# A change to a kernel

A Trainium2 kernel in raw Bass. Each change is traced through the code before it is run; then its result is given, and at the end why.

## The inputs

From the reference program:

~~~python
D_MODEL = 1024
BATCH = 1
SEQ = 512
DEPTH = 2
DEC_BATCH = 8
DEC_SEQ = 4
PAST_LEN = 2048
PAGE_SIZE = 128
N_EVEN = (DEPTH + 1) // 2
N_ODD = DEPTH // 2
CONV_K = 3
EPS = 1e-6
A_WIDTH = D_MODEL // 2
B_HEADS = 8
B_KV_HEADS = 2
B_GROUP = B_HEADS // B_KV_HEADS
B_HEAD_DIM = (D_MODEL // 2) // B_HEADS
WINDOW = 128
AB_SPLITS = [A_WIDTH, 2 * A_WIDTH, 3 * A_WIDTH, 3 * A_WIDTH + B_HEADS * B_HEAD_DIM,
             3 * A_WIDTH + (B_HEADS + B_KV_HEADS) * B_HEAD_DIM]
D_IN_AB = 3 * A_WIDTH + (B_HEADS + 2 * B_KV_HEADS) * B_HEAD_DIM
D_MIX_AB = A_WIDTH + B_HEADS * B_HEAD_DIM
C_HEADS = 8
C_DK = 128
C_DV = D_MODEL // C_HEADS
C_DK_T = C_HEADS * C_DK
C_DV_T = C_HEADS * C_DV
D_IN_C = 2 * C_DK_T + 2 * C_DV_T
HGRN_CHUNK = 64
D_FF = ((8 * D_MODEL // 3 + 255) // 256) * 256
kernel_name = 'hybrid_shortconv_swa_hgrn2_convffn_step'
_drawn_inputs = setup_inputs
def setup_inputs(seed: int = 0) -> dict:
    key = jax.random.key(seed)
    ks = jax.random.split(key, 24)
    f32 = jnp.float32
    def nrm(k, shape, scale=1.0):
        return scale * jax.random.normal(k, shape, f32)
    win_buf = min(WINDOW, PAST_LEN)
    return {
        'x_prompt': nrm(ks[0], (BATCH, SEQ, D_MODEL)),
        'x_sample': nrm(ks[1], (DEC_BATCH, DEC_SEQ, D_MODEL)),
        'state_conv_a': nrm(ks[2], (N_EVEN, DEC_BATCH, CONV_K - 1, A_WIDTH)),
        'cache_swa_k': nrm(ks[3], (N_EVEN, DEC_BATCH, win_buf, B_KV_HEADS, B_HEAD_DIM)),
        'cache_swa_v': nrm(ks[4], (N_EVEN, DEC_BATCH, win_buf, B_KV_HEADS, B_HEAD_DIM)),
        'state_hgrn': nrm(ks[5], (N_ODD, DEC_BATCH, C_HEADS, C_DK, C_DV), 0.3),
        'state_ffn_conv': nrm(ks[6], (DEPTH, DEC_BATCH, CONV_K - 1, D_FF), 0.5),
        'norm_mix_pre': 1.0 + nrm(ks[7], (DEPTH, D_MODEL), 0.02),
        'norm_mix_post': 1.0 + nrm(ks[8], (DEPTH, D_MODEL), 0.02),
        'norm_ffn_pre': 1.0 + nrm(ks[9], (DEPTH, D_MODEL), 0.02),
        'norm_ffn_post': 1.0 + nrm(ks[10], (DEPTH, D_MODEL), 0.02),
        'w_in_ab': nrm(ks[11], (N_EVEN, D_MODEL, D_IN_AB), D_MODEL ** -0.5),
        'conv_a_w': nrm(ks[12], (N_EVEN, CONV_K, A_WIDTH), CONV_K ** -0.5),
        'attn_sinks': nrm(ks[13], (N_EVEN, B_HEADS)),
        'w_out_ab': nrm(ks[14], (N_EVEN, D_MIX_AB, D_MODEL), D_MIX_AB ** -0.5),
        'w_in_c': nrm(ks[15], (N_ODD, D_MODEL, D_IN_C), D_MODEL ** -0.5),
        'hgrn_lb_logits': nrm(ks[16], (DEPTH, C_DK_T)),
        'hgrn_norm_g': 1.0 + nrm(ks[17], (N_ODD, C_DV), 0.02),
        'w_out_c': nrm(ks[18], (N_ODD, C_DV_T, D_MODEL), C_DV_T ** -0.5),
        'w_ffn_up': nrm(ks[19], (DEPTH, D_MODEL, 2 * D_FF), D_MODEL ** -0.5),
        'ffn_conv_w': nrm(ks[20], (DEPTH, CONV_K, D_FF), CONV_K ** -0.5),
        'w_ffn_down': nrm(ks[21], (DEPTH, D_FF, D_MODEL), D_FF ** -0.5),
    }
def setup_inputs(seed=0):
    import zlib
    import numpy as np
    out = dict(_drawn_inputs(seed))
    spreads = {}
    factors = {'norm_ffn_post': 2.914, 'hgrn_norm_g': 5.283}
    for name, (base, spread) in spreads.items():
        noise = np.random.default_rng([zlib.crc32(name.encode()), seed]).standard_normal(out[name].shape)
        drawn = base * np.exp(spread * noise) if base else spread * noise
        out[name] = __import__('jax').numpy.asarray(drawn.astype(out[name].dtype))
    for name, factor in factors.items():
        out[name] = (out[name] * factor).astype(out[name].dtype)
    return out
~~~

## The kernel

This version passes the check below. Parts that the changes do not touch are left out, as marked.

~~~python
from contextlib import ExitStack
import numpy as np
import concourse.bass as bass
from concourse import mybir
F32 = mybir.dt.float32
F32R = mybir.dt.float32r
I32 = mybir.dt.int32
ALU = mybir.AluOpType
ACT = mybir.ActivationFunctionType
AX_X = mybir.AxisListType.X
P = 128
D = 1024
TP, NB, TS = 512, 8, 4
T = TP + NB * TS
H = T // 2
KD = D // P
A_W = 512
CA = A_W // P
WIN = 128
NBLK = TP // WIN
HD = 64
GRP = 4
# ... lines 23 to 31 left out
NEG = -1e30
PHASES = [("in_ab", 18, 8), ("out_ab", 8, 8), ("up0", 2 * KF, 8), ("down0", 2 * KD, KFH),
          ("in_c", 4 * HEADS, 8), ("out_c", 8, 8), ("up1", 2 * KF, 8), ("down1", 2 * KD, KFH)]
UNIT0, TILE0, _n, _t = {}, {}, 0, 0
for _name, _units, _kt in PHASES:
    UNIT0[_name], TILE0[_name] = _n, _t
# ... lines 38 to 48 left out
MIX_PRE, MIX_POST, FFN_PRE, FFN_POST = range(4)
def gain_col(kind, layer):
    return V_GAIN + (kind * 2 + layer) * KD
# ... lines 52 to 54 left out
    first = (kt + 1) // 2
    return n, h, (0, first)[h], (first, kt - first)[h]
HALF = (KFH + 1) // 2 * P
class Steps:
    def __init__(self, sem):
        self.sem, self.n = sem, 0
    def mark(self, ins):
        ins.then_inc(self.sem, 1)
        self.n = self.n + 1
    def wait(self, eng):
        eng.wait_ge(self.sem, self.n)
# ... lines 66 to 70 left out
    bias = np.where(ok[:, None], -slopes[None, :, None] * dist[:, None], NEG).astype(np.float32)
# ... lines 72 to 90 left out
def build(nc, dram):
    ctx = ExitStack()
    def sb(name, shape, dt=F32, at=ctx):
        return at.enter_context(nc.sbuf_tensor(name, shape, dt))
    def bank(name):
        return ctx.enter_context(nc.psum_tensor(name, [P, 512], F32))
    def sem(name):
        return ctx.enter_context(nc.semaphore(name))
    with ctx:
        x = sb("x", [P, KD, T])
        rstd = sb("rstd", [P, T])
        S = [sb(f"scratch{i}", [P, T]) for i in range(4)]
        vec = sb("vec", [P, NV])
        lb = sb("lb", [P, 8, HEADS])
        eps = sb("eps", [P, 1])
        arrival = sb("arrival", [P, 6])
        ones = sb("ones", [P, P])
# ... lines 108 to 119 left out
        with ExitStack() as at:
            mix = sb("mix", [P, KD, T], F32, at)
            over = sb("mix_rest", [P, KD, T], F32, at)
            with ExitStack() as a:
                y_hi = sb("y_hi", [P, KD, T], F32R, a)
                y_lo = sb("y_lo", [P, KD, T], F32R, a)
                with ExitStack() as b:
# ... lines 127 to 134 left out
                    bias = sb("bias", [P, 8, 2 * WIN], F32, b)
# ... lines 136 to 143 left out
                with ExitStack() as b:
# ... lines 145 to 148 left out
                    AT = sb("AT", [P, TP], F32, b)
# ... lines 150 to 165 left out
        acc = [ctx.enter_context(nc.psum_tensor(f"acc{i}", [P, 2, 512], F32)) for i in range(2)]
        A = [bank(f"aux{i}") for i in range(4)]
        raw_ready = [sem(f"raw_ready{i}") for i in range(4)]
        hi_ready = sem("hi_ready")
        lo_ready = sem("lo_ready")
        half_done = sem("half_done")
        evac = sem("evac")
        x_in = [sem(f"x_in{k}") for k in range(KD)]
        const_in = sem("const_in")
        const_a = sem("const_a")
        const_c = sem("const_c")
# ... lines 177 to 182 stand in the diff
        h_ready = sem("h_ready")
# ... lines 184 to 190 stand in the diff
        tap_ready = sem("tap_ready")
        conv_done = sem("conv_done")
        act_done = sem("act_done")
        gate_ready = sem("gate_ready")
        g_hi_ready = sem("g_hi_ready")
        g_ready = sem("g_ready")
        act_step, dve_step, pool_step = sem("act_step"), sem("dve_step"), sem("pool_step")
        qbd_ready, kc_ready = sem("qbd_ready"), sem("kc_ready")
        vT_done, vT_copied = sem("vT_done"), sem("vT_copied")
        s_done, s_biased, p_exp, p_sum, p_ready = [sem(n) for n in
                                                   ("s_done", "s_biased", "p_exp", "p_sum", "p_ready")]
        pT_done, pT_copied, o_done, yb_hi, yb_lo = [sem(n) for n in
# ... lines 203 to 210 left out
        def tile(name, i):
            return TILE0[name] + i + 1
        def tok2(ap):
            return ap.rearrange("p (a b) -> p a b", a=2)
        def sample(ap, n=TS):
            return ap.rearrange("p (b t) -> p b t", b=NB)
        acc_v = [a[:, :, 0:H] for a in acc]
        block = ctx.enter_context(nc.Block())
        @block.sync
        def _(sp_q):
# ... lines 221 to 227 left out
            def unit(name, u, i):
                n, kt_ = UNIT0[name] + u, half_of(2 * UNIT0[name])[3] + half_of(2 * UNIT0[name] + 1)[3]
                if not isinstance(i, int) or n + 4 * i >= 4:
                    sp_q.wait_ge(lo_ready, 2 * (n + 4 * i) - 6)
                src = dram["w_" + name]
                sp_q.dma_start(raw[n % 4][:, 0:kt_ * P], src[u + 4 * i, :, :]
                               ).then_inc(raw_ready[n % 4], 16)
            for name, units, kt_ in PHASES:
                if name == "in_ab":
                    for u in range(units):
                        unit(name, u, 0)
                        if u == 3:
                            sp_q.dma_start(kc[:, :, 0:WIN], dram["kcT"]).then_inc(const_a, 16)
                            sp_q.dma_start(vc[:], dram["vc"].rearrange("b k f -> k b f")).then_inc(const_a, 16)
                            sp_q.dma_start(bias[:], dram["c_bias"]).then_inc(const_a, 16)
                            sp_q.dma_start(bias_s[:], dram["c_bias_s"]).then_inc(const_a, 16)
                    continue
# ... lines 245 to 250 stand in the diff
                n, half_, _, kts = half_of(m + off if isinstance(off, int) else m)
                slot = n % 2
                pe.wait_ge(lo_ready, m + 1 + off)
                for k in range(kts):
                    cols = slice(half_ * HALF + k * P, half_ * HALF + (k + 1) * P)
                    kk_ = kt_base + k
                    if tile_waits is not None:
                        pe.wait_ge(*tile_waits(kk_))
                    passes = [(w_hi, moving[0]), (w_hi, moving[1]), (w_lo, moving[0])]
                    for q, (w, mv) in enumerate(passes):
                        for t in range(2):
                            mm = pe.matmul(acc[out][:, t, 0:H], w[slot][:, cols], mv[:, kk_, t * H:(t + 1) * H],
# ... lines 263 to 272 stand in the diff
            def values_transposed(part):
                if part == 0:
                    pe.wait_ge(evac, tile("in_ab", 5))
                    for n in range(NBLK):
                        mm = pe.transpose(A[2][:, n * P:(n + 1) * P], v_sb[:, n * P:(n + 1) * P], ident[:])
                else:
# ... lines 279 to 281 left out
                    for b in range(4):
                        c = TP + (b0 + b) * TS
                        mm = pe.transpose(A[4 - part][0:TS, b * P:(b + 1) * P], v_sb[:, c:c + TS], ident[:])
                mm.then_inc(vT_done, 1)
            def sample_scores():
# ... lines 287 to 289 left out
                for b in range(NB):
                    r = 32 * (b % 4)
                    mm = pe.matmul(A[b // 4][r:r + 32, 0:WIN + TS], qbd[:, b, :], kc[:, b, :], start=True, stop=True)
                mm.then_inc(s_done, 1)
            def sample_probs_transposed():
                pe.wait_ge(p_ready, 1)
                pe.wait_ge(vT_copied, 3)
                for c in range(2):
                    pe.transpose(A[2][:, c * P:(c + 1) * P], pr_s[:, c, 0:WIN], ident[:])
                    mm = pe.transpose(A[3][0:TS, c * P:(c + 1) * P], pr_s[:, c, WIN:WIN + TS], ident[:])
                mm.then_inc(pT_done, 1)
            def sample_out():
                pe.wait_ge(pT_copied, 2)
                for b in range(NB):
                    r = 32 * (b % 4)
                    pe.matmul(A[2][:, 32 * b:32 * b + 32], vc[:, b, :], pT_s[:, b // 4, r:r + 32], start=True, stop=False)
                    mm = pe.matmul(A[2][:, 32 * b:32 * b + 32], vnew[:, b, :], pT_n[:, b // 4, r:r + 32],
                                   start=False, stop=True)
                mm.then_inc(o_done, 1)
            def scores(s):
# ... lines 310 to 313 left out
                for j in range(GRP):
                    mm = pe.matmul(A[j // 2][:, (j % 2) * 256 + lo_k:(j % 2) * 256 + 256],
# ... lines 316 to 318 left out
            def probs_transposed(s):
# ... lines 320 to 323 left out
                for c in range(1 if s < 2 else 0, 2):
                    for j in range(GRP):
                        mm = pe.transpose(A[2 + c][:, j * P:(j + 1) * P], pr[s % 2][:, j, c * WIN:(c + 1) * WIN], ident[:])
                mm.then_inc(pT_done, 1)
            def attention_out(s):
                n, g = divmod(s, 2)
                pe.wait_ge(pT_copied, 2 * s + 4)
                first = 1 if n == 0 else 0
                for c in range(first, 2):
                    mm = pe.matmul(A[2][64 * g:64 * g + 64, :], vtok[:, n - 1 + c, 64 * g:64 * g + 64], pT[:, c, :],
                                   start=c == first, stop=c == 1)
                mm.then_inc(o_done, 1)
# ... lines 336 to 343 left out
            pe.wait_ge(const_in, 64)
            for u in range(18):
                if u >= 2:
                    pe.wait_ge(evac, u - 1)
# ... lines 348 to 354 stand in the diff
            def out_phase(name, moving, norm, ready):
                for i in range(2):
                    for u in range(4):
                        tile = 4 * i + u
                        pe.wait_ge(evac, TILE0[name] + tile - 1)
                        for e in range(2):
                            m = 2 * (UNIT0[name] + tile) + e
                            half(m, 0, u % 2, moving, 4 * e, e == 0, e == 1, ready if tile == 0 else None)
                stats(norm)
            def yb_ready(k):
                return (g_ready, k + 1) if k < CA else (yb_lo, 9)
            out_phase("out_ab", (y_hi, y_lo), 1, yb_ready)
            def ffn(layer):
                name = f"up{layer}"
                norm = 2 + 4 * layer
                def up(i, peeled_first):
                    for u in range(4):
                        pe.wait_ge(evac, TILE0[name] + u - 1 + 4 * i)
# ... lines 373 to 379 stand in the diff
                    up(i, False)
                name = f"down{layer}"
                def down(i, peeled_first):
                    for tile in range(2):
                        pe.wait_ge(evac, TILE0[name] + tile - 1 + 2 * i)
                        for r in range(2):
                            if peeled_first and tile == 0:
                                pe.wait_ge(g_ready, CA + KF * layer + (KFH, KF)[r])
                            for e in range(2):
                                half(2 * (UNIT0[name] + 2 * tile + r) + e, 8 * i, tile, (g_hi, g_lo),
                                     KFH * r + 6 * e, r == 0 and e == 0, r == 1 and e == 1)
                down(0, True)
                with pe.Fori(1, KD // 2) as i:
                    down(i, False)
                stats(norm + 1)
            ffn(0)
            def levels(hd, which):
                b = (1, 2, 3, 0, 1)[which]
                lhs, rhs = (E2, E1) if which == 0 else (lev[which - 1], lev[which - 1])
                for c in range(NCH):
                    cs = slice(c * CH, (c + 1) * CH)
                    mm = pe.matmul(A[b][:, cs], lhs[:, cs], rhs[:, cs], start=True, stop=True)
                mm.then_inc(C["al_done"], 1)
            def hgrn_tick(t, prev, cur):
                if prev is not None:
# ... lines 405 to 423 left out
                    if t == 3:
# ... lines 425 to 427 left out
                        for c in range(NCH):
                            cs = slice(c * CH, (c + 1) * CH)
                            mm = pe.matmul(A[3][:, cs], vt[:, c, :], AT[:, cs], start=True, stop=c == 0)
                            if c:
                                mm = pe.matmul(A[3][:, cs], Sst[:, c - 1, :], qG[:, cs], start=False, stop=True)
                        pe.matmul(A[2][:, 0:NB * TS], vt_s[:], AT_s[:], start=True, stop=False,
                                  skip_group_check=True)
                        for b in range(NB):
                            mm = pe.matmul(A[2][:, b * TS:(b + 1) * TS], S0[:, b, :], qG[:, TP + b * TS:TP + (b + 1) * TS],
# ... lines 437 to 443 left out
                if cur is not None:
# ... lines 445 to 457 left out
                    if t == 7:
# ... lines 459 to 461 left out
                        for c in range(NCH):
                            mm = pe.matmul(A[2][:, c * P:(c + 1) * P], kt[:, c, :], vt[:, c, :], start=True, stop=True)
                        mm.then_inc(C["u_done"], 1)
                        pe.wait_ge(C["vbd_ready"], cur + 1)
                        pe.matmul(A[3][:, :], kt_s[:], vbd[:, 0:4, :], start=True, stop=True
                                  ).then_inc(C["us_done"], 1)
            def head(hd, prev, first):
                for u in range(4):
                    pe.wait_ge(evac, TILE0["in_c"] + u - 1 + 4 * hd)
# ... lines 471 to 477 stand in the diff
            with pe.Fori(1, HEADS) as hd:
                head(hd, hd - 1, False)
            for t in range(5):
# ... lines 481 to 486 left out
        def _(act):
            step = Steps(act_step)
            def split(m, off):
                s = m + off if isinstance(off, int) else m
# ... lines 491 to 493 left out
                if h_ == 0:
                    act.wait_ge(raw_ready[n % 4], 16 * ((m // 2) // 4 + 1) + (off * 2))
                if not isinstance(off, int) or s >= 4:
# ... lines 497 to 520 stand in the diff
            for k in range(KD):
                act.wait_ge(x_in[k], 16)
                act.activation(h_hi[:, k, :], x[:, k, :], ACT.Copy, scale=vec[:, gain_col(MIX_PRE, 0) + k:
                                                                          gain_col(MIX_PRE, 0) + k + 1]
# ... lines 525 to 531 stand in the diff
                    for c in range(2):
                        act.activation(pr_s[:, c, :], pr_s[:, c, :], ACT.Exp, bias=sm_s[:, 0, c:c + 1],
                                       accum_out=sm_s[:, 1, c:c + 1])
                    act.activation(sm_s[:, 3, :], sm_s[:, 2, :], ACT.Exp).then_inc(p_exp, 1)
                    return
                w = slice(WIN, 2 * WIN) if s < 2 else slice(0, 2 * WIN)
                z = sm[:, s % 2]
                for j in range(GRP):
                    act.activation(pr[s % 2][:, j, w], pr[s % 2][:, j, w], ACT.Exp, bias=z[:, 0, j:j + 1],
                                   accum_out=z[:, 1, j:j + 1])
                act.activation(z[:, 3, :], z[:, 2, :], ACT.Exp).then_inc(p_exp, 1)
# ... lines 543 to 555 left out
            def attention_hi(s):
                act.wait_ge(o_done, s + 2)
                if s < 0:
                    for g in range(2):
                        r = slice(64 * g, 64 * g + 64)
                        src = A[2][r, 0:256].rearrange("p (b c) -> p b c", b=NB)[:, :, 16 * g:16 * g + 16]
# ... lines 562 to 582 left out
            for m in range(36):
# ... lines 584 to 591 left out
                if m >= 12 and r == 5:
                    act.wait_ge(evac, tile("in_ab", 8 + 3 * c))
# ... lines 594 to 596 left out
                if m == 12:
                    act.wait_ge(evac, tile("in_ab", 4))
                    act.dma_start(dram["o_kp"], k_sb[:, TP - WIN:TP]).then_inc(stored, 16)
                    act.wait_ge(kc_ready, 1)
                    act.wait_ge(const_a, 64)
                    act.dma_start(dram["o_ks"], kc[:, :, TS:TS + WIN]).then_inc(stored, 16)
                    act.wait_ge(vT_copied, 3)
                    act.dma_start(dram["o_vp"], vtok[:, NBLK - 1, :]).then_inc(stored, 16)
                    act.dma_start(dram["o_vs"][:, 0:WIN - TS, :].rearrange("b k f -> k b f"), vc[TS:WIN, :, :]
                                  ).then_inc(stored, 16)
# ... lines 607 to 614 stand in the diff
                        split(2 * (UNIT0[name] + k) + e + 4, 0)
                    out_tile(tile(name, k), norm, k, k % 2)
            def boundary(post, pre_kind, layer):
                norm_root(post, S[3])
                if post == 3:
                    for to, name in ((masks, "c_masks"), (mask_s, "c_mask_s"), (own, "c_own"), (keep, "c_keep")):
                        act.dma_start(to[:], dram[name]).then_inc(const_c, 16)
                    act.dma_start(S0[:], dram["state0"][0, :, :, :]).then_inc(state0_in, 16)
                pre = (post + 1) // 2
                if pre == 4:
                    return
                with act.Fori(0, KD // 2) as i:
                    normed(pre, gain_col(pre_kind, layer), i)
# ... lines 628 to 630 left out
            def ffn(layer):
                name = f"up{layer}"
                def up(i, s_off, first=False):
                    for u in range(2):
                        pair = CA + KF * layer + u + 2 * i
                        for t in range(4):
# ... lines 637 to 647 left out
                            if t == 3:
                                act.wait_ge(evac, tile(name, 2 * u + 1) + 4 * i)
                                act.copy(g_hi[:, u + 2 * i, :], S[3][:]).then_inc(g_hi_ready, 1)
                up(0, 0, True)
                act.preload_act_table_set("gelu_apprx_tanh_and_others")
                with act.Fori(1, KF // 2 - 1) as i:
                    up(i, 0)
                up(KF // 2 - 1, 8 * (KF // 2 - 1))
                name = f"down{layer}"
                def down(i, s_off):
                    for e in range(2):
                        for t in range(4):
                            split(2 * UNIT0[name] + 4 * e + t + 4 + s_off, 8 * i if s_off == 0 else 0)
# ... lines 661 to 668 stand in the diff
            act.activation(lb[:, 1:3, :], lb[:, 1:3, :], ACT.Exp).then_inc(C["lb_done"], 1)
            STEPS_C = 6
            def hgrn_tick(t, prev, cur):
                if prev is not None:
                    if t == 0:
                        act.wait_ge(C["gn_ready"], prev + 1)
                        step.mark(act.activation(sg[:], sg[:], ACT.Exp, scale=-1.0))
                        step.wait(act)
                        step.mark(act.activation(sg[:], sg[:], ACT.Ln, bias=1.0))
                        step.wait(act)
                        act.activation(sg[:], sg[:], ACT.Exp, scale=-1.0).then_inc(C["sg_ready"], 1)
                    if t == 1:
                        act.wait_ge(C["snew_ready"], 2 * prev + 2)
                        act.dma_start(dram["o_ss"][prev, :, :, :], Snew[:]).then_inc(state_out, 16)
                        act.dma_start(dram["o_sp"][prev, :, :], Sst[:, NCH - 1, :]).then_inc(state_out, 16)
# ... lines 684 to 690 left out
                    if t == 4:
                        act.wait_ge(C["ostat_done"], prev + 1)
                        for z in range(2):
                            step.mark(act.activation(S[3][:, z * H:(z + 1) * H], A[z][:, 0:H], ACT.Ln, bias=eps[:],
                                                       scale=1.0 / P))
# ... lines 696 to 754 left out
        def _(dve):
# ... lines 756 to 765 left out
            def col(c, k):
                return vec[:, c + k:c + k + 1] if isinstance(k, int) else vec[:, bass.ds(k + c, 1)]
# ... lines 768 to 840 left out
            def attention_lo(s):
                dve.wait_ge(yb_hi, s + 2)
                if s < 0:
                    for g in range(2):
                        r = slice(64 * g, 64 * g + 64)
                        src = A[2][r, 0:256].rearrange("p (b c) -> p b c", b=NB)[:, :, 16 * g:16 * g + 16]
                        src = src.rearrange("p b (j t) -> p b j t", j=GRP)
                        hi, lo = [y[r, CA:KD, TP:T].rearrange("p j (b t) -> p b j t", b=NB) for y in (y_hi, y_lo)]
# ... lines 849 to 860 left out
            lower_bounds_a()
            for m in range(36):
                split(m + 4, 0)
                u = m // 2
# ... lines 865 to 871 stand in the diff
                        dve.scalar_tensor_tensor(tok2(q_sb[:, u, :]), src, HD ** -0.5, r2, ALU.mult, ALU.mult
                                                 ).then_inc(evac, 1)
                    elif u < 6:
                        dve.tensor_tensor(tok2((k_sb, v_sb)[u - 4][:]), src, r2, ALU.mult).then_inc(evac, 1)
                    elif r == 0:
                        if c:
                            dve.wait_ge(g_ready, c)
                        dve.tensor_tensor(tok2(S[0][:]), src, r2, ALU.mult).then_inc(evac, 1)
                    elif r == 1:
                        dve.wait_ge(gate_ready, 2 * c + 1)
                        dve.tensor_tensor(tok2(S[3][:]), src, tok2(S[0][:]), ALU.mult).then_inc(evac, 1)
                    else:
                        dve.wait_ge(gate_ready, 2 * c + 2)
                        dve.tensor_tensor(tok2(S[0][:]), src, tok2(S[1][:]), ALU.mult).then_inc(evac, 1)
# ... lines 886 to 894 left out
            def out_tile(u_done, out, k):
                dve.wait_ge(half_done, u_done)
                dve.tensor_copy(tok2(mix[:, k, :]), acc_v[out]).then_inc(evac, 1)
            def out_phase(name):
                for k in range(KD):
                    for e in range(2):
# ... lines 901 to 919 stand in the diff
                name = f"up{layer}"
                def up(i, s_off, first=False):
                    for u in range(2):
                        j = u + 2 * i
                        pair = CA + KF * layer + j
                        w = V_CONVF + layer * 3 * KF
                        for t in range(4):
                            split(2 * UNIT0[name] + 4 * u + t + 4 + s_off, 8 * i if s_off == 0 else 0)
# ... lines 928 to 934 stand in the diff
                                conv(S[0], col(w, j), col(w + KF, j), pair, pair)
                            if t == 3:
                                dve.wait_ge(half_done, 2 * UNIT0[name] + 4 * u + 4 + 8 * i)
                                dve.wait_ge(gate_ready, pair + CA + 1)
                                dve.tensor_tensor(tok2(S[3][:]), acc_v[1], tok2(S[2][:]), ALU.mult).then_inc(evac, 1)
# ... lines 940 to 942 left out
                base = step.n
                up(0, 0, True)
                per = step.n - base
                base = step.n
# ... lines 947 to 982 left out
            def hgrn_tick(t, prev, cur):
# ... lines 984 to 1007 left out
                                          ).then_inc(C["oy_lo"], 1)
                if cur is None:
                    return
# ... lines 1011 to 1017 stand in the diff
                    dve.wait_ge(evac, tile("in_c", 0) + 4 * cur)
                    dve.tensor_scalar(S[0][:], S[0][:], -80.0, None, ALU.max).then_inc(C["fl_ready"], 1)
                if t == 2:
                    dve.wait_ge(C["sig_ready"], cur + 1)
                    one_lb = lb[:, 7, cur:cur + 1] if isinstance(cur, int) else lb[:, 7, bass.ds(cur, 1)]
                    low = lb[:, 6, cur:cur + 1] if isinstance(cur, int) else lb[:, 6, bass.ds(cur, 1)]
                    dve.scalar_tensor_tensor(kk[:], S[0][:], one_lb, S[1][:], ALU.mult, ALU.mult)
                    step.mark(dve.tensor_scalar(S[1][:], S[1][:], one_lb, low, ALU.mult, ALU.add))
                    step.wait(dve)
                    dve.tensor_scalar(S[1][:], S[1][:], F_FLOOR, None, ALU.max).then_inc(C["ff_ready"], 1)
                    dve.wait_ge(C["lf_ready"], cur + 1)
                    dve.tensor_tensor_scan(G[:], keep[:], S[1][:], 0.0, ALU.mult, ALU.add).then_inc(C["G_ready"], 1)
                if t == 3:
                    dve.tensor_tensor(tok2(qn[:]), src, r2, ALU.mult).then_inc(evac, 1)
# ... lines 1032 to 1088 left out
            base, STEPS_C = step.n, 4
# ... lines 1090 to 1094 left out
            assert step.n == base + STEPS_C * (HEADS - 1), step.n - base
# ... lines 1096 to 1099 left out
            ffn(1)
        @block.gpsimd
        def _(pool):
            pool.memset(ones[:], 1.0).then_inc(set_up, 1)
# ... lines 1104 to 1125 stand in the diff
                    pool.wait_ge(conv_done, count)
                step.mark(pool.tensor_copy(sp[:, :, 0:2], state()))
                step.mark(pool.tensor_copy(sp[:, :, 2:2 + TS], sample(src[:, TP:T])))
# ... lines 1129 to 1135 stand in the diff
            pool.wait_ge(set_up, 3)
            for g in range(2):
                r = slice(64 * g, 64 * g + 64)
                if g:
# ... lines 1140 to 1142 left out
            pool.wait_ge(evac, tile("in_ab", 4))
# ... lines 1144 to 1158 left out
            for m in range(12, 36):
                c, r = divmod(m - 12, 6)
                if r == 1:
                    pool.wait_ge(evac, tile("in_ab", 6 + 3 * c))
                    pool.tensor_tensor(S[0][:], S[0][:], rstd[:], ALU.mult).then_inc(gate_ready, 1)
                if r == 3:
                    conv_side(S[3], lambda: st_a[:, c, :, :], lambda: tail_a[:, c, :], c, tile("in_ab", 7 + 3 * c))
                if r == 4:
                    pool.wait_ge(conv_done, c + 1)
# ... lines 1168 to 1177 stand in the diff
                    step.n = base + 3 * j
                    pair = CA + KF * layer + j
                    conv_side(S[0], lambda: st_f[:, layer, j, :, :], lambda: tail_f[:, layer, j, :], pair,
                              tile(f"up{layer}", 0) + 2 * j)
                    pool.wait_ge(act_done, KF * layer + j + 1)
# ... lines 1183 to 1193 stand in the diff
                    pool.wait_ge(C["sg_ready"], prev + 1)
                    pool.tensor_tensor(sg[:], sg[:], gn[:], ALU.mult).then_inc(C["gs_ready"], 1)
                if cur is not None:
                    pool.wait_ge(C["kd_exp"], cur + 1)
                    pool.tensor_tensor(kd[:], kd[:], kk[:], ALU.mult).then_inc(C["kd_ready"], 1)
                if prev is not None:
# ... lines 1200 to 1202 left out
                if cur is not None:
# ... lines 1204 to 1223 left out
            pool.wait_ge(half_done, 2 * UNIT0["in_c"])
            pool.memset(AT[:], 0.0).then_inc(set_up, 1)
            pool.memset(AT_s[:], 0.0).then_inc(set_up, 1)
            hgrn(None, 0)
            with pool.Fori(1, HEADS) as hd:
                hgrn(hd - 1, hd)
# ... lines 1230 to 1239 stand in the diff
            pool.dma_start(dram["o_ca"], tail_a[:]).then_inc(stored_late, 16)
# ... lines 1241 to 1251 stand in the diff
    f = {k: np.asarray(v) for k, v in a.items()}
    xt = np.concatenate([f["x_prompt"][0], f["x_sample"].reshape(NB * TS, D)], 0).T
    def units(w, cols, kt=8):
        out = []
        for r0, c in cols:
            blk = w[r0:r0 + kt * P, c] if isinstance(c, np.ndarray) else w[r0:r0 + kt * P, c:c + P]
# ... lines 1258 to 1274 left out
    def cols(v):
# ... lines 1276 to 1292 left out
def kernel(**inputs):
# ... lines 1294 to 1296 left out
    arrays, dram = {}, {}
    for name, a in {**_layouts(inputs), **shape_tables()}.items():
        a = np.ascontiguousarray(a)
        arrays["in_" + name] = a
        dram[name] = nc.dram_tensor("in_" + name, a.shape, mybir.dt.from_np(a.dtype), kind="ExternalInput").ap()
    for name, shape in _OUTS.items():
        dram[name] = nc.dram_tensor(name, shape, F32, kind="ExternalOutput").ap()
# ... lines 1304 to 1316 left out
~~~

## The check

Each version is built for the chip and then run in the instruction-level simulator with its race detector on. The run must end, and the outputs must be finite and agree with the reference within bounds. A version can fail by a data race, a semaphore race, a deadlock, NaN or inf, wrong values, a read of memory that it has not written, or a refusal by the build. The simulator fills memory that was never written with NaN and refuses most reads of bytes that still belong to an earlier tile. The race detector takes semaphore waits and drains, with what follows from them, as order. Queue order serves between TensorE's matmuls and transposes, except in the row-tile case below; on another engine it does not order a compute instruction's write after an earlier compute instruction's read, whatever the distance. It also counts as data races, when nothing orders them, two engines on one PSUM bank and 32-partition quadrant, reads included; two matmuls from different row tiles of one tiling mode into one bank and quadrant; and two Pool instructions in which different Q7 cores both read or both write the same 16 partitions, the cores being counted from each operand's start partition. A wait on an engine's compute instruction covers its earlier compute instructions. Most reads of SBUF or PSUM bytes last written under another tensor's name are refused, padding included.

## Change 1, to the kernel above

~~~diff
--- before.py
+++ after.py
@@ -177,6 +177,7 @@
         state0_in = sem("state0_in")
         stored = sem("stored")
         stored_late = sem("stored_late")
+        x_out = sem("x_out")
         state_out = sem("state_out")
         set_up = sem("set_up")
         h_hi_ready = sem("h_hi_ready")
@@ -184,7 +185,7 @@
         x_new = sem("x_new")
         sq_ready = sem("sq_ready")
         sq_added = sem("sq_added")
-        ssq_clear = sem("ssq_clear")
+        mix_scaled = sem("mix_scaled")
         stat_done = sem("stat_done")
         rstd_ready = sem("rstd_ready")
         sp_ready = sem("sp_ready")
@@ -245,6 +246,10 @@
                 with sp_q.Fori(0, units // 4) as i:
                     for u in range(4):
                         unit(name, u, i)
+            for k in range(KD):
+                sp_q.wait_ge(x_new, 3 * KD + k + 1)
+                sp_q.dma_start(dram["o_x"][:, k, :], x[:, k, :]).then_inc(x_out, 16)
+            sp_q.wait_ge(x_out, 16 * KD)
         @block.tensor
         def _(pe):
             def half(m, off, out, moving, kt_base, start, stop, tile_waits=None):
@@ -263,10 +268,13 @@
                                            start=start and k == 0 and q == 0, stop=stop and k == kts - 1 and q == 2)
                 mm.then_inc(half_done, 1)
             def stats(norm):
-                pe.wait_ge(sq_added, KD * (norm + 1))
-                for t in range(2):
-                    mm = pe.matmul(A[t][:, 0:H], ones[:], S[2][:, t * H:(t + 1) * H], start=True, stop=True)
-                mm.then_inc(stat_done, 1)
+                for src, ready, count in ((S[2], sq_added, KD - 1), (S[1], sq_ready, KD)):
+                    pe.wait_ge(ready, count * (norm + 1))
+                    for t in range(2):
+                        mm = pe.matmul(A[t][:, 0:H], ones[:], src[:, t * H:(t + 1) * H], start=src is S[2],
+                                       stop=src is S[1])
+                        if src is S[1]:
+                            mm.then_inc(stat_done, 1)
             def tile_ready(norm):
                 return lambda k: (h_ready, KD * norm + k + 1)
             h = (h_hi, h_lo)
@@ -348,7 +356,7 @@
                 for e in range(2):
                     m = 2 * u + e
                     half(m, 0, u % 2, h, 4 * e, e == 0, e == 1, tile_ready(0) if u == 0 else None)
-                    if m == 1:
+                    if m == 2:
                         stats(0)
                     for f in extra.get(m, []):
                         f()
@@ -373,7 +381,7 @@
                         for e in range(2):
                             half(2 * (UNIT0[name] + u) + e, 8 * i, u % 2, h, 4 * e, e == 0, e == 1,
                                  tile_ready(norm // 2) if peeled_first and u == 0 else None)
-                            if peeled_first and u == 0 and e == 1:
+                            if peeled_first and u == 1 and e == 0:
                                 stats(norm)
                 up(0, True)
                 with pe.Fori(1, KF // 2) as i:
@@ -471,7 +479,7 @@
                     for e in range(2):
                         half(2 * (UNIT0["in_c"] + u) + e, 8 * hd, u % 2, h, 4 * e, e == 0, e == 1,
                              tile_ready(2) if first and u == 0 else None)
-                        if first and u == 0 and e == 1:
+                        if first and u == 1 and e == 0:
                             stats(4)
                         hgrn_tick(2 * u + e, prev, hd)
             head(0, None, True)
@@ -497,24 +505,24 @@
                     act.wait_ge(half_done, m - 3 + off)
                 cols = slice(kt0 * P, (kt0 + kts) * P)
                 act.copy(w_hi[n % 2][:, h_ * HALF:h_ * HALF + kts * P], raw[n % 4][:, cols]).then_inc(hi_ready, 1)
-            def squares(src, count, e, buffer_wait=True):
-                if buffer_wait and (not isinstance(count, int) or count >= 2):
-                    act.wait_ge(sq_added, count - 1)
-                act.activation(S[e][:], src(), ACT.Square).then_inc(sq_ready, 1)
+            def buffer_free(norm, k):
+                if not isinstance(k, int) or (KD - 1) * norm + k >= 2:
+                    act.wait_ge(sq_added, (KD - 1) * norm - 1 + k)
             def norm_root(norm, out):
-                act.wait_ge(stat_done, norm + 1)
                 for t in range(2):
-                    step.mark(act.activation(out[:, t * H:(t + 1) * H], A[t][:, 0:H], ACT.Ln, bias=eps[:], scale=1.0 / D))
-                step.wait(act)
-                act.activation(out[:], out[:], ACT.Exp, scale=-0.5).then_inc(rstd_ready, 1)
+                    cols = slice(t * H, (t + 1) * H)
+                    act.wait_ge(stat_done, 2 * norm + t + 1)
+                    step.mark(act.activation(out[:, cols], A[t][:, 0:H], ACT.Ln, bias=eps[:], scale=1.0 / D))
+                    step.wait(act)
+                    act.activation(out[:, cols], out[:, cols], ACT.Exp, scale=-0.5).then_inc(rstd_ready, 1)
             def normed(pre, col, i):
                 for e in range(2):
                     k = 2 * i + e
-                    act.wait_ge(sq_added, KD * 2 * pre + k - 1)
+                    buffer_free(2 * pre, k)
                     act.wait_ge(x_new, KD * (pre - 1) + 1 + k)
                     act.activation(h_hi[:, k, :], x[:, k, :], ACT.Copy, scale=vec[:, bass.ds(k + col, 1)]
                                    ).then_inc(h_hi_ready, 1)
-                    squares(lambda: x[:, k, :], KD * 2 * pre + k, e, False)
+                    act.activation(S[e][:], x[:, k, :], ACT.Square).then_inc(sq_ready, 1)
             act.preload_act_table_set("natural_log_exp_and_others")
             act.wait_ge(set_up, 3)
             act.wait_ge(const_in, 64)
@@ -525,7 +533,8 @@
                                ).then_inc(h_hi_ready, 1)
                 if k < 4:
                     split(k, 0)
-                squares(lambda: x[:, k, :], k, k % 2)
+                buffer_free(0, k)
+                act.activation(S[k % 2][:], x[:, k, :], ACT.Square).then_inc(sq_ready, 1)
             def exps(s):
                 act.wait_ge(p_sum, 2 * s + 3)
                 if s < 0:
@@ -607,8 +616,9 @@
                     act.dma_start(dram["o_vs"][:, WIN - TS:WIN, :].rearrange("b k f -> k b f"), vnew[:]
                                   ).then_inc(stored, 16)
             def out_tile(count, norm, k, e):
+                buffer_free(norm, k)
                 act.wait_ge(evac, count)
-                squares(lambda: mix[:, k, :], KD * norm + k, e)
+                act.activation(S[e][:], mix[:, k, :], ACT.Square).then_inc(sq_ready, 1)
             def out_phase(name, norm):
                 for k in range(KD):
                     for e in range(2):
@@ -661,8 +671,8 @@
                         out_tile(tile(name, e) + 2 * i, 3 + 4 * layer, 2 * i + e, e)
                 with act.Fori(0, KD // 2 - 1) as i:
                     down(i, 0)
+                act.preload_act_table_set("natural_log_exp_and_others")
                 down(KD // 2 - 1, 8 * (KD // 2 - 1))
-                act.preload_act_table_set("natural_log_exp_and_others")
                 boundary(3 + 4 * layer, MIX_PRE, 1)
             ffn(0)
             act.wait_ge(C["lb_ready"], 1)
@@ -865,7 +875,7 @@
                 if m % 2:
                     dve.wait_ge(half_done, m + 1)
                     if u == 0:
-                        dve.wait_ge(rstd_ready, 1)
+                        dve.wait_ge(rstd_ready, 2)
                     src, r2 = acc_v[u % 2], tok2(rstd[:])
                     c, r = divmod(u - 6, 3)
                     if u < 4:
@@ -901,19 +911,31 @@
                         split(2 * (UNIT0[name] + k) + e + 4, 0)
                     out_tile(2 * (UNIT0[name] + k) + 2, k % 2, k)
             def boundary(post, layer, pre_kind, pre_layer):
-                dve.wait_ge(rstd_ready, post + 1)
+                dve.wait_ge(rstd_ready, 2 * (post + 1))
                 pre = (post + 1) // 2
-                kind = MIX_POST if post % 4 == 1 else FFN_POST
-                pg = gain_col(kind, layer)
-                base = step.n
-                with dve.Fori(0, KD) as k:
-                    step.n = base + k
-                    step.mark(dve.scalar_tensor_tensor(mix[:, k, :], mix[:, k, :], col(pg, k), S[3][:], ALU.mult, ALU.mult))
-                    step.wait(dve)
-                    dve.tensor_tensor(x[:, k, :], x[:, k, :], mix[:, k, :], ALU.add).then_inc(x_new, 1)
+                pg = gain_col(MIX_POST if post % 4 == 1 else FFN_POST, layer)
+                def add(k):
+                    dve.scalar_tensor_tensor(x[:, k, :], mix[:, k, :], col(pg, k), x[:, k, :], ALU.mult, ALU.add
+                                             ).then_inc(x_new, 1)
+                def lo(k):
                     if pre < 4:
                         h_lo_tile(pre, k, gain_col(pre_kind, pre_layer))
-                step.n = base + KD
+                def tile_pair(i):
+                    step.mark(dve.tensor_tensor(mix[:, 2 * i, :], mix[:, 2 * i, :], S[3][:], ALU.mult))
+                    if not isinstance(i, int):
+                        lo(2 * i - 1)
+                    step.wait(dve)
+                    add(2 * i)
+                    dve.wait_ge(mix_scaled, KD // 2 * (pre - 1) + 1 + i)
+                    add(2 * i + 1)
+                    lo(2 * i)
+                tile_pair(0)
+                base = step.n
+                with dve.Fori(1, KD // 2) as i:
+                    step.n = base + i - 1
+                    tile_pair(i)
+                step.n = base + KD // 2 - 1
+                lo(KD - 1)
             out_phase("out_ab")
             boundary(1, 0, FFN_PRE, 0)
             def ffn(layer):
@@ -928,7 +950,7 @@
                             if t == 1:
                                 dve.wait_ge(half_done, 2 * UNIT0[name] + 4 * u + 2 + 8 * i)
                                 if first and u == 0:
-                                    dve.wait_ge(rstd_ready, 3 + 4 * layer)
+                                    dve.wait_ge(rstd_ready, 2 * (3 + 4 * layer))
                                 dve.wait_ge(sp_ready, pair)
                                 dve.tensor_tensor(tok2(S[0][:]), acc_v[0], tok2(rstd[:]), ALU.mult).then_inc(evac, 1)
                             if t == 2:
@@ -1011,7 +1033,7 @@
                 if t % 2:
                     dve.wait_ge(half_done, 2 * UNIT0["in_c"] + t + 1 + 8 * cur)
                     if isinstance(cur, int) and cur == 0 and t == 1:
-                        dve.wait_ge(rstd_ready, 5)
+                        dve.wait_ge(rstd_ready, 10)
                 src, r2 = acc_v[u % 2], tok2(rstd[:])
                 if t == 1:
                     dve.tensor_tensor(tok2(S[0][:]), src, r2, ALU.mult).then_inc(evac, 1)
@@ -1104,22 +1126,35 @@
             pool.memset(eps[:], EPS).then_inc(set_up, 1)
             pool.memset(qbd[:], 0.0).then_inc(set_up, 1)
             step = Steps(pool_step)
-            def clear_sum(norm):
-                if norm:
-                    pool.wait_ge(stat_done, norm)
-                pool.memset(S[2][:], 0.0).then_inc(ssq_clear, 1)
-            def add_squares(norm):
-                base = KD * norm
-                pool.wait_ge(ssq_clear, norm + 1)
-                def add(i):
-                    for e in range(2):
-                        pool.wait_ge(sq_ready, base + e + 1 + 2 * i)
-                        if norm or e or not isinstance(i, int):
-                            pool.wait_ge(sq_added, base + e + 2 * i)
-                        pool.tensor_tensor(S[2][:], S[2][:], S[e][:], ALU.add).then_inc(sq_added, 1)
-                add(0)
-                with pool.Fori(1, KD // 2) as i:
-                    add(i)
+            def add_squares(norm, post=False):
+                def scale(i):
+                    k = 2 * i + 1
+                    pool.tensor_tensor(mix[:, k, :], mix[:, k, :], S[3][:], ALU.mult).then_inc(mix_scaled, 1)
+                def add(k):
+                    pool.wait_ge(sq_ready, KD * norm + 1 + k)
+                    pool.wait_ge(sq_added, (KD - 1) * norm + k)
+                    e = k % 2 if isinstance(k, int) else 0
+                    pool.tensor_tensor(S[2][:], S[2][:], S[e][:], ALU.add).then_inc(sq_added, 1)
+                if post:
+                    pool.wait_ge(rstd_ready, 2 * norm)
+                    scale(0)
+                    scale(1)
+                if norm < 8:
+                    if norm:
+                        pool.wait_ge(stat_done, 2 * norm)
+                    pool.wait_ge(sq_ready, KD * norm + 2)
+                    pool.tensor_tensor(S[2][:], S[0][:], S[1][:], ALU.add).then_inc(sq_added, 2)
+                if post:
+                    scale(2)
+                if norm < 8:
+                    add(2)
+                    add(3)
+                if post:
+                    scale(3)
+                if norm < 8:
+                    add(4)
+                    add(5)
+                    add(6)
             def conv_side(src, state, tail, count, input_out):
                 pool.wait_ge(evac, input_out)
                 if not isinstance(count, int) or count:
@@ -1129,7 +1164,6 @@
                 step.wait(pool)
                 step.mark(pool.tensor_copy(tail(), src[:, TP - 2:TP]))
                 pool.tensor_copy(state(), sp[:, :, TS:TS + 2]).then_inc(sp_ready, 1)
-            clear_sum(0)
             add_squares(0)
             pool.wait_ge(const_in, 64)
             pool.wait_ge(evac, tile("in_ab", 3))
@@ -1168,10 +1202,8 @@
                     pool.tensor_tensor(S[1][:], S[1][:], rstd[:], ALU.mult).then_inc(gate_ready, 1)
                 for s in steps_of.get(m, []):
                     normalise(s)
-            clear_sum(1)
             add_squares(1)
-            clear_sum(2)
-            add_squares(2)
+            add_squares(2, post=True)
             def ffn(layer):
                 base = step.n
                 with pool.Fori(0, KF) as j:
@@ -1183,11 +1215,8 @@
                     pool.tensor_tensor(S[2][:], S[2][:], rstd[:], ALU.mult).then_inc(gate_ready, 1)
                 step.n = base + 3 * KF
                 pool.wait_ge(evac, tile(f"up{layer}", 2 * KF - 1))
-                clear_sum(3 + 4 * layer)
                 add_squares(3 + 4 * layer)
-                if layer == 0:
-                    clear_sum(4)
-                    add_squares(4)
+                add_squares(4 + 4 * layer, post=True)
             ffn(0)
             def hgrn(prev, cur):
                 if prev is not None:
@@ -1230,10 +1259,8 @@
             hgrn(HEADS - 1, None)
             pool.wait_ge(C["osq_ready"], HEADS)
             pool.wait_ge(C["ostat_done"], HEADS)
-            clear_sum(5)
             add_squares(5)
-            clear_sum(6)
-            add_squares(6)
+            add_squares(6, post=True)
             ffn(1)
             pool.wait_ge(sp_ready, CA + 2 * KF)
             step.wait(pool)
@@ -1241,11 +1268,8 @@
             pool.dma_start(dram["o_cs"], st_a[:]).then_inc(stored_late, 16)
             pool.dma_start(dram["o_fp"], tail_f[:]).then_inc(stored_late, 16)
             pool.dma_start(dram["o_fs"], st_f[:]).then_inc(stored_late, 16)
-            for k in range(KD):
-                pool.wait_ge(x_new, 4 * KD - KD + k + 1)
-                pool.dma_start(dram["o_x"][:, k, :], x[:, k, :]).then_inc(stored_late, 16)
             pool.wait_ge(stored, 16 * 5)
-            pool.wait_ge(stored_late, 16 * (4 + KD))
+            pool.wait_ge(stored_late, 16 * 4)
             pool.wait_ge(state_out, 32 * HEADS)
 INPUTS = {}
 def _layouts(a):
~~~

### Trace

1. The diff, hunk by hunk.
 - Semaphores: `x_out` is added and `mix_scaled` replaces `ssq_clear`.
 - SP: stores `o_x` after the weight loads.
 - PE `stats`: sums S[2] (7 squares) and then S[1] (the 8th) into A[0] and A[1], with two `stat_done` increments per norm. Stats 0, 2, 4 and 6 are issued one half later.
 - ACT: `squares` becomes `buffer_free` plus a Square. `norm_root` works by halves, with two `rstd_ready` increments. A table preload moves up.
 - DVE: `rstd_ready` waits are doubled. `boundary` multiplies even mix tiles by S[3] and does a fused add.
 - Pool: the memset goes, the first add takes S[0]+S[1] with an increment of 2, and odd mix tiles are scaled.

2. Does `sq_added` count correctly? Per norm there is +2, then `add(2)`, `add(3)`, `add(4)`, `add(5)`, `add(6)`, so 7. `stats` waits for `(KD - 1) * (norm + 1)`: 7 for norm 0, 56 for norm 7. `add(k)` waits for `(KD - 1) * norm + k`: for k=2 the value 7n+2, exactly what the first add leaves; for k=6 the value 7n+6. Each read-modify-write of S[2] is thus ordered after the one before.

3. Is a square overwritten before it is summed? `buffer_free` waits for 7n-1+k. For k=2 that is 7n+1, first met at 7n+2, after S[0] and S[1] were both read. For k=4 it is 7n+3, after `add(2)`. For k=7 it is 7n+6, after `add(5)` read the previous S[1]. Those three hold.

4. For k=0 the wait is 7n-1, which does not cover the previous norm's `add(6)` reading S[0]; for k=1 it does not cover PE reading S[1]. Is there another order? `normed` follows `norm_root(post, ...)` on ACT, whose `stat_done` waits follow `stats`, which waited for 7n and then read S[1]. An odd norm follows the even norm's root: DVE's `rstd_ready` waits of 2, 6, 10 and 14 gate the evacuations, and `out_tile` waits on later `evac` values. Both reads are covered on either path.

5. PE: S[2] gets `start=True`, S[1] gets `start=False`. The two open groups lie in banks A[0] and A[1]. The Trainium skill's PSUM page says `first_mm` clears bits in its own bank and written quadrants only, so interleaving them is harmless. The 8th square is k=7 in S[1], and `sq_ready` 8(n+1) is exactly its increment.

6. Can PE overwrite A[0] while ACT still reads the previous statistics? The S[2] pass needs `sq_added` of this norm, hence squares that ACT issues after the previous `norm_root`. In `norm_root`, half t waits for `2 * norm + t + 1`, and PE increments in order t=0, t=1. While ACT reads A[0], PE may write A[1], a different bank. Each Ln is marked and waited for before its Exp, and there are still two marks per root.

7. Readers of `rstd` or S[3] need both halves. The printed waits are 2, `2 * (post + 1)`, 6 and 14 in ffn, 10 in `in_c`, and `2 * norm` on Pool: for norm 2 the value 4, for norm 8 the value 16. All are even and match the root concerned.

8. Do the later `stats` calls block? In `in_ab`, m=2 is u=1; the `evac` wait begins at u=2. In `up`, u=1 waits for `TILE0[name]`, the previous phase's tiles only. Halves 0 to 3 of the next phase were split ahead by the `+ 4` offsets before `boundary`. `in_c` now runs tick 1 before `stats(4)`; part of PE's tick code is left out, but the printed DVE tick produces its first gate data only from t=1 onwards, after `rstd_ready` 10. The printed lines show no wait that closes a cycle.

9. Pool and boundary, post=1, pre=1. Pool waits for 4 and scales mix 1 and 3. DVE multiplies mix 0, waits on its own mark, adds x 0, waits `mix_scaled` 1, adds x 1, does `lo(0)`. ACT squares 0 and 1; Pool's first add passes. At i=1 DVE does `lo(1)`, adds 2, waits `mix_scaled` 2, adds 3. Pool does `scale(2)`, `add(2)`, `add(3)`, `scale(3)`, without needing x 5. At i=2 DVE needs 3, already given. At i=3 `lo(5)` needs ACT's k=5, which needs 7n+4 from `add(3)`; then `mix_scaled` 4 comes from `scale(3)`. `lo(7)` needs k=7, hence `add(5)`; Pool waits on nothing of DVE beyond x_new, and on that only through ACT's squares. The cycle question closes.

10. Marks: `tile_pair(0)` leaves b+1, the loop starts at `base + i - 1`, i=3 ends at base+3, and `step.n = base + KD // 2 - 1` agrees. `mix_scaled` rises 4 per post and is waited for as 4(pre-1)+1+i; the last is 16. Norm 8 still runs all four scales. The old count, one mark per k, shows that `h_lo_tile` adds none.

11. Is Pool's write to an odd mix tile ordered after DVE's copy and ACT's square? Its `rstd_ready` wait follows that root, which follows every square, which waited on `evac`. The fused add waits `mix_scaled`. A later S[3] write by DVE comes after its four `mix_scaled` waits and its own step waits. x 0 to 7 are added in order, so `x_new` counts stay right. The arithmetic is the same product regrouped.

12. First write of S[2]: Pool waits `stat_done` 2n, so PE is finished with it; norms 3 and 7 keep the `evac` wait, norm 5 the `osq_ready` and `ostat_done` waits. With the memset gone, both sources are freshly written squares, so nothing unwritten is read.

13. `then_inc(sq_added, 2)`: the skill's quick reference says compute semaphores increment by 1. Whether a 2 is refused is not settled by the printed lines; no printed instruction shows it as illegal. This is a remaining build doubt.

14. SP: `x_new` 25 to 32 are the last boundary's adds, nothing writes x afterwards, and `x_out` 128 is eight DMAs of 16. Pool's `stored_late` wait drops to four stores. The preload moves before `down(KD // 2 - 1, ...)`, whose printed work is copies and squares; the skill names cheap functions as filler in every set, and a load is placed before an activation that lacks one.

15. No fault was found on the traced paths. The riskiest new access is Pool's in-place scaling of odd mix tiles beside DVE; `dve.wait_ge(mix_scaled, KD // 2 * (pre - 1) + 1 + i)` closes it. What remains is the increment of 2 and the unseen PE tick. The version is expected to pass.

Verdict before the run: it passes the check (chance of passing: 82 in 100).

### Result

The version passed the check.

## Why change 1 passed

A near version failed with a data race:

~~~text
PsumBankConflict: PSUM bank conflict (core 0): DVE READ(acc0) and the earlier Activation READ(acc0) both use PSUM bank 0, partitions 0-31, and nothing orders them: the earlier instruction is Activation instruction #148 and engine DVE is only synchronized with Activation instructions through #147.
Prior Instruction I-5544 : ACT Activation wait:S[sq_added]>=6 out=[dt.float32@scratch0_set:[[544, 128], [1, 544]]] in=[dt.float32@acc0_set:[[1024, 128], [512, 2], [1, 272]], 0, 1, 0] func=ActivationFunctionType.Square  update:S[sq_ready]++1
[cut]
~~~

From that version to this one:

~~~diff
--- before.py
+++ after.py
@@ -366,6 +366,4 @@
                         tile = 4 * i + u
                         pe.wait_ge(evac, TILE0[name] + tile - 1)
-                        if tile >= 2:
-                            pe.wait_ge(sq_ready, KD * norm + tile - 1)
                         for e in range(2):
                             m = 2 * (UNIT0[name] + tile) + e
@@ -393,6 +391,4 @@
                     for tile in range(2):
                         pe.wait_ge(evac, TILE0[name] + tile - 1 + 2 * i)
-                        if not peeled_first:
-                            pe.wait_ge(sq_ready, KD * (norm + 1) + tile - 1 + 2 * i)
                         for r in range(2):
                             if peeled_first and tile == 0:
@@ -620,13 +616,13 @@
                     act.dma_start(dram["o_vs"][:, WIN - TS:WIN, :].rearrange("b k f -> k b f"), vnew[:]
                                   ).then_inc(stored, 16)
-            def out_tile(u_done, norm, k, e):
-                act.wait_ge(half_done, u_done)
+            def out_tile(count, norm, k, e):
                 buffer_free(norm, k)
-                act.activation(tok2(S[e][:]), acc_v[e], ACT.Square).then_inc(sq_ready, 1)
+                act.wait_ge(evac, count)
+                act.activation(S[e][:], mix[:, k, :], ACT.Square).then_inc(sq_ready, 1)
             def out_phase(name, norm):
                 for k in range(KD):
                     for e in range(2):
                         split(2 * (UNIT0[name] + k) + e + 4, 0)
-                    out_tile(2 * (UNIT0[name] + k) + 2, norm, k, k % 2)
+                    out_tile(tile(name, k), norm, k, k % 2)
             def boundary(post, pre_kind, layer):
                 norm_root(post, S[3])
@@ -673,5 +669,5 @@
                         for t in range(4):
                             split(2 * UNIT0[name] + 4 * e + t + 4 + s_off, 8 * i if s_off == 0 else 0)
-                        out_tile(2 * UNIT0[name] + 4 * e + 4 + 8 * i, 3 + 4 * layer, 2 * i + e, e)
+                        out_tile(tile(name, e) + 2 * i, 3 + 4 * layer, 2 * i + e, e)
                 with act.Fori(0, KD // 2 - 1) as i:
                     down(i, 0)
~~~

The place that could break most easily is the square of each output tile, because DVE evacuates the same tile from PSUM. In this version ACT's `out_tile` runs `act.wait_ge(evac, count)` and squares `mix[:, k, :]`, so DVE's `tensor_copy(tok2(mix[:, k, :]), acc_v[out])` has finished and ACT never opens the accumulator bank.

The near version ran `act.wait_ge(half_done, u_done)` and squared `acc_v[e]`. DVE's copy also waits on `half_done`, so PE releases both readers and nothing orders them with each other. The message says this: DVE READ(acc0) against Activation READ(acc0), bank 0, DVE synchronized only through #147. The printed ACT instruction waits for `sq_added` 6 and writes scratch0, which fits norm 1, k=0: 7·1-1+0. The DVE partner is likely the copy of tile 0; its own line is cut.

The deciding rule is that two engines may not use one PSUM bank and quadrant unordered, reads included. The message applies it, and the Trainium skill's PSUM page reports the collision for ScalarE-read with VectorE-read. The near version's extra PE waits on `sq_ready` held back later matmuls and could not order the two reads of one tile.

The trace in hindsight. The forecast was right. Step 11 carries the deciding order, "which follows every square, which waited on `evac`", but uses it for Pool's write to mix and never asks whether ACT and DVE share an accumulator bank; the riskiest access the trace names, in step 15, is Pool's scaling. The counts recompute: `sq_added` 7 per norm, `mix_scaled` up to 16, `stat_done` and `rstd_ready` two per norm, `x_out` 128. Step 8 leans on left-out PE tick lines, and the pass shows that no deadlock arises there. Step 13's doubt is settled for the build and simulator: `then_inc(sq_added, 2)` is accepted. On a chip it is not run.

To carry over. When a change moves where a second engine reads a matmul result, check that the engine evacuating that PSUM bank is ordered with it: a shared wait on the matmul orders neither read against the other, and two reads still collide.
